# A change to a kernel

A Trainium2 kernel in raw Bass. Each change is traced through the code before it is run; then its result is given, and at the end why.

## The inputs

From the reference program:

~~~python
D_MODEL = 1024
BATCH = 1
SEQ = 512
DEPTH = 2
GRID_W = 64
CTX_LEN = 256
HEAD_DIM = 64
N_HEADS = D_MODEL // HEAD_DIM
A_HEADS = 3 * N_HEADS // 8
A_KV = 2
B_HEADS = N_HEADS // 4
C_HEADS = N_HEADS - A_HEADS - B_HEADS
C_KV = 2
MIX_WIDTH = N_HEADS * HEAD_DIM
WINDOW = 128
A_BLOCK = 128
NA_KH = 8
NA_KW = 16
NA_QCOLS = 16
NA_SLAB = NA_QCOLS + NA_KW
C_BLOCK = 128
FFN_HIDDEN = ((8 * D_MODEL + 3 * 256 - 1) // (3 * 256)) * 256
ROPE_THETA = 10000.0
EPS = 1e-6
NEG_INF = -1e30
_IN_WIDTHS = (A_HEADS * HEAD_DIM, A_KV * HEAD_DIM, A_KV * HEAD_DIM,
              B_HEADS * HEAD_DIM, B_HEADS * HEAD_DIM, B_HEADS * HEAD_DIM,
              C_HEADS * HEAD_DIM, C_KV * HEAD_DIM, C_KV * HEAD_DIM)
IN_WIDTH = sum(_IN_WIDTHS)
IN_SPLIT_POINTS = tuple(int(v) for v in np.cumsum(_IN_WIDTHS)[:-1])
kernel_name = 'hymba_style_diffusion_hybrid_block'
_drawn_inputs = setup_inputs
def setup_inputs(seed: int = 0) -> dict:
    key = jax.random.key(seed)
    ks = jax.random.split(key, 17)
    f32 = jnp.float32
    def nrm(k, shape, s):
        return jax.random.normal(k, shape, f32) * s
    return {
        'x': nrm(ks[0], (BATCH, SEQ, D_MODEL), 1.0),
        'c': nrm(ks[1], (BATCH, D_MODEL), 1.0),
        'ctx': nrm(ks[2], (BATCH, CTX_LEN, D_MODEL), 1.0),
        'c_ctx': nrm(ks[3], (D_MODEL,), 1.0),
        'w_mod': nrm(ks[4], (DEPTH, D_MODEL, 6 * D_MODEL), 0.5 * D_MODEL ** -0.5),
        'b_mod': nrm(ks[5], (DEPTH, 6 * D_MODEL), 0.01),
        'norm_attn': 1.0 + nrm(ks[6], (DEPTH, D_MODEL), 0.01),
        'norm_ffn': 1.0 + nrm(ks[7], (DEPTH, D_MODEL), 0.01),
        'w_in': nrm(ks[8], (DEPTH, D_MODEL, IN_WIDTH), D_MODEL ** -0.5),
        'qk_norm': 1.0 + nrm(ks[9], (DEPTH, 6, HEAD_DIM), 0.01),
        'sink': nrm(ks[10], (DEPTH, A_HEADS), 0.5),
        'rpb': nrm(ks[11], (DEPTH, B_HEADS, 2 * NA_KH - 1, 2 * NA_KW - 1), 0.1),
        'w_out': nrm(ks[12], (DEPTH, MIX_WIDTH, D_MODEL), MIX_WIDTH ** -0.5),
        'w_gate': nrm(ks[13], (DEPTH, D_MODEL, FFN_HIDDEN), D_MODEL ** -0.5),
        'w_up': nrm(ks[14], (DEPTH, D_MODEL, FFN_HIDDEN), D_MODEL ** -0.5),
        'w_down': nrm(ks[15], (DEPTH, FFN_HIDDEN, D_MODEL), FFN_HIDDEN ** -0.5),
    }
def setup_inputs(seed=0):
    import zlib
    import numpy as np
    out = dict(_drawn_inputs(seed))
    spreads = {}
    factors = {'b_mod': 4.519, 'norm_attn': 8.0, 'norm_ffn': 8.0, 'qk_norm': 8.0, 'sink': 8.0, 'rpb': 8.0}
    for name, (base, spread) in spreads.items():
        noise = np.random.default_rng([zlib.crc32(name.encode()), seed]).standard_normal(out[name].shape)
        drawn = base * np.exp(spread * noise) if base else spread * noise
        out[name] = __import__('jax').numpy.asarray(drawn.astype(out[name].dtype))
    for name, factor in factors.items():
        out[name] = (out[name] * factor).astype(out[name].dtype)
    return out
~~~

## The kernel

This version passes the check below. Parts that the changes do not touch are left out, as marked.

~~~python
from contextlib import ExitStack
import numpy as np
import concourse.bass as bass
from concourse import mybir
F32 = mybir.dt.float32
I32 = mybir.dt.int32
F32R = mybir.dt.float32r
F16 = mybir.dt.float16
BF16 = mybir.dt.bfloat16
ALU = mybir.AluOpType
ACT = mybir.ActivationFunctionType
AX_X = mybir.AxisListType.X
P = 128
D = 1024
KT = D // P
LAT, CTX = 512, 256
TOK = LAT + CTX
DEPTH = 2
GRID_W, ROWS = 64, 8
HD = 64
# ... lines 21 to 23 left out
SCALE = HD ** -0.5
NEG = -1e30
LAG = 3
SHIFT = 14 * float(np.log(2.0))
# ... lines 28 to 33 stand in the diff
UNITS_PER_LAYER = 16 + KT + sum(2 * n + KT for n in CHUNKS)
A0, B0, C0 = 0, 640, 1408
QKV = (
    [("v", 0, None, (A0 + 512, A0 + 576)), ("k", 3, 1, (A0 + 384, A0 + 448))]
# ... lines 38 to 47 left out
QK_UNITS = [j for j, (w, *_) in enumerate(QKV) if w[0] != "v"]
N_LOCAL = sum(w in ("kb", "qb") for w, *_ in QKV)
SLAB = [0, 8, 24, 32]
# ... lines 51 to 55 left out
def attention_steps(layer):
    out = []
    def latent(group, q0, kt, v0, o0):
        for i in range(3):
            for half in range(2):
                for qb in range(4):
                    lo, hi = (max(qb - 1, 0), min(qb + 2, 4)) if group == "A" else (0, 4)
# ... lines 63 to 86 left out
    for h in range(4):
        for cb in range(4):
            v0 = V_AT[2 + h // 2] + 64 * (h % 2)
            out.append(dict(group="B", q=Q_HEAD[4 + h // 2][h % 2], k=K_HEAD[6 + h // 2][h % 2], q0=128 * cb,
                            k0=ROWS * SLAB[cb], local=256,
# ... lines 92 to 109 left out
    before = [p for p in STEPS[:g] if p["layer"] == s["layer"]][-2:]
# ... lines 111 to 142 left out
BANK_AT = {item: i for i, item in enumerate(BANKS)}
def trunk(nc, x, c, ctx, c_ctx, w_mod, b_mod, norm_attn, norm_ffn, w_in, qk_norm, sink, rpb, w_out,
          w_gate, w_up, w_down, k_ident, k_pairs, k_swap, k_cos, k_sin, k_window, k_columns, out):
    inv_dram = nc.dram_tensor("inv_rows", [2, 2, TOK], F32, kind="Internal").ap()
    bias_dram = nc.dram_tensor("bias_rows", [DEPTH * 4 * 15, 16 * 48], F32, kind="Internal").ap()
    with ExitStack() as stack:
        at = [(nc.sbuf_base + 63) // 64 * 64]
        def place(name, shape, dt, where=None):
            size = (2 if dt in (F16, BF16) else 4) * int(np.prod(shape[1:]))
            addr = at[0] if where is None else where
            if where is None:
                at[0] += (size + 63) // 64 * 64
            return nc.alloc_sbuf_tensor_at(name, shape, dt, offset=addr)
        def sem(name):
            return stack.enter_context(nc.semaphore(name))
# ... lines 158 to 161 left out
        ident = place("ident", [P, P], F32)
        pair_ones = place("pair_ones", [P, P], F32)
        swap = place("swap", [P, P], F32)
        ones = place("ones", [P, P], F32)
        cos = place("cos", [P, LAT], F32)
        sin = place("sin", [P, LAT], F32)
        window = place("window", [P, 2, P], BF16)
        columns = place("columns", [P, 3, 32], F32)
        eps = place("eps", [P, 1], F32)
        root_first = place("root_first", [P, 1], F32)
# ... lines 172 to 175 left out
        score_scale = place("score_scale", [P, 3, DEPTH * 3], F32)
        v_max = place("v_max", [P, DEPTH * 4, 2], F32)
        v_scale = place("v_scale", [P, DEPTH * 4, 2], F32)
        turnstile = place("turnstile", [P, 1], F32)
        vecs = place("vecs", [P, P + N_ROWS], F32)
        silu_c = place("silu_c", [P, 2 * KT], F32)
# ... lines 182 to 185 left out
        sinks = place("sinks", [P, DEPTH * 6], F32)
        mod = place("mod", [P, DEPTH, N_MOD, 2], F32)
        gain = place("gain", [P, DEPTH, 2, KT, 2], F32)
        norm_at = at[0]
        sq = [place(f"sq{i}", [P, TOK], F32) for i in range(2)]
        root = place("root", [P, TOK], F32)
# ... lines 192 to 198 stand in the diff
        stat = place("stat", [P, 4, 96], F32, a0 + 30912)
        wide = place("wide", [P, 4, ROWS, 48], F32, a0 + 32448)
        o_sum = [place(f"o_sum{i}", [P, 4, HD], F32, a0 + 38592 + i * 1024) for i in range(2)]
        mod_row = [place(f"mod_row{i}", [4, P], F32, a0 + 40640 + i * 512) for i in range(2)]
        b0 = at[0]
        v = place("v", [P, 64 * 128], F16)
        ks = place("ks", [P, 8, 2, TOK], F16)
# ... lines 206 to 211 stand in the diff
        tokens = place("tokens", [P, 6, D], F32, b0)
        raw_q = [place(f"raw_q{i}", [P, TOK], F32, (c0, c0 + 3072, b0 + 40960)[i]) for i in range(3)]
        q_n = [place(f"q_n{i}", [P, LAT], F32, c0 + 6144 + i * 2048) for i in range(2)]
# ... lines 215 to 218 left out
        mod_rows = place("mod_rows", [2, MOD_FIRST * P], F32, c0 + 2048)
        mod_chunk = place("mod_chunk", [P, 8, 2 * P], F32, b0 + 49152)
        mod_acc = place("mod_acc", [P, 2, 2 * P], F32, b0 + 57344)
        silu_g = [place(f"silu_g{i}", [P, TOK], F32, c0 + i * 3072) for i in range(2)]
        prod = [place(f"prod{i}", [P, TOK], F32, c0 + 6144 + i * 3072) for i in range(2)]
        zeros = place("zeros", [P, 1, 64], F32, c0)
# ... lines 225 to 228 left out
        acc = [stack.enter_context(nc.psum_tensor(f"acc{i}", [P, 1024], F32)) for i in range(2)]
        side = stack.enter_context(nc.psum_tensor("side", [P, 1024], F32))
        small = stack.enter_context(nc.psum_tensor("small", [P, 512], F32))
        mod_ps = stack.enter_context(nc.psum_tensor("mod_ps", [P, 512], F32))
        inv_b = [inv, root]
        turned_at = [side[:, 0:512], side[:, 512:1024], mod_ps[:, :]]
# ... lines 235 to 241 stand in the diff
        inv_out = [sem(f"inv_out{i}") for i in range(2)]
        inv_in = [sem(f"inv_in{i}") for i in range(2)]
        mod_start_done, mod_rows_ready, mod_first = sem("mod_start_done"), sem("mod_rows_ready"), sem("mod_first")
        mod_chunk_in, mod_step, mod_sum, mod_late = sem("mod_chunk_in"), sem("mod_step"), sem("mod_sum"), sem("mod_late")
        vecs_in = sem("vecs_in")
        wide_in = sem("wide_in")
        out_in = sem("out_in")
        filled, zeros_set, passed = sem("filled"), sem("zeros_set"), sem("passed")
        hi_w, split_ready, unit_done = sem("hi_w"), sem("split_ready"), sem("unit_done")
        vec_ps, vec_ready, silu_c_ready = sem("vec_ps"), sem("vec_ready"), sem("silu_c_ready")
        masks_ready, sinks_ready = sem("masks_ready"), sem("sinks_ready")
        scale_step, rows_ready, scale_ps, scale_ready = sem("scale_step"), sem("rows_ready"), sem("scale_ps"), sem("scale_ready")
        t_ready, t_hi, t_lo = sem("t_ready"), sem("t_hi"), sem("t_lo")
        stack_in = [sem(f"stack_in{i}") for i in range(2)]
        v_step, v_scaled = sem("v_step"), sem("v_scaled")
        mod_ready, gain_ready = sem("mod_ready"), sem("gain_ready")
        xt_ps, xt_act, xt_dve = sem("xt_ps"), sem("xt_act"), sem("xt_dve")
        sq_ready, ssq_part, root_ready, inv_ready = sem("sq_ready"), sem("ssq_part"), sem("root_ready"), sem("inv_ready")
        inv_spread = sem("inv_spread")
        scaled_ready, h_hi, h_lo = sem("scaled_ready"), sem("h_hi"), sem("h_lo")
        qkv_copied, q_sq, q_ssq, q_root, q_inv = sem("qkv_copied"), sem("q_sq"), sem("q_ssq"), sem("q_root"), sem("q_inv")
        q_normed, q_swapped, q_cos_ready, q_sin_ready, q_ready = (
            sem("q_normed"), sem("q_swapped"), sem("q_cos_ready"), sem("q_sin_ready"), sem("q_ready"))
# ... lines 265 to 276 left out
        def u_in(l):
            return l * (UNITS_PER_LAYER + len(ATTN_MOD))
        def u_mod(n):
            return 16 + n
        def u_out(l):
            return u_in(l) + 16 + (len(ATTN_MOD) if l == 0 else 0)
# ... lines 283 to 286 left out
        def width(l):
            return TOK if l < DEPTH - 1 else LAT
# ... lines 289 to 298 left out
        def by_col(ap):
            return ap.rearrange("p (c r) -> p r c", r=ROWS)
        @block.sync
# ... lines 302 to 314 stand in the diff
                sp.wait_ge(split_ready, u - 1)
                sp.dma_start(raw_w[u % 2][:, :, :], w_mod[ll, :, P * m:P * m + P].rearrange("(k p) n -> p k n", p=P)
                             ).then_inc(raw_in[u % 2], 16)
            def inv_to_dram(l, j):
# ... lines 319 to 322 left out
                sp.wait_ge(q_row, i + 1)
                if i >= 2:
                    sp.wait_ge(inv_in[i % 2], 16 * 2 * (i // 2))
                rows = bass.AP(inv_dram.tensor, (i % 2) * 2 * TOK, [[P, 2 * w // P], [1, P]])
                sp.dma_start(rows, inv_row[i % 2][0:2 * w // P, :]).then_inc(inv_out[i % 2], 16)
            def inv_from_dram(l, j):
# ... lines 329 to 332 left out
                sp.wait_ge(inv_out[i % 2], 16 * (i // 2 + 1))
                if i % N_QK < 2:
                    sp.wait_ge(scaled_ready, (2 * l + 1) * KT)
                else:
                    sp.wait_ge(q_normed, i - 1)
                for half in range(2):
                    src = bass.AP(inv_dram.tensor, (i % 2) * 2 * TOK + half * w, [[0, 64], [1, w]])
                    sp.dma_start(inv_b[i % 2][64 * half:64 * half + 64, 0:w], src).then_inc(inv_in[i % 2], 16)
            def stack_up(l, j):
# ... lines 342 to 347 left out
                for half in range(2):
                    own = q_split[i % 2][64 * half:64 * half + 64]
                    for part in range(2):
                        if kind[0] == "q":
                            sp.dma_start(qs[64 * part:64 * part + 64, Q_HEAD[t][half], 0:w], own[:, part, 0:w]
                                         ).then_inc(stack_in[i % 2], 16)
                        else:
                            for row in range(2):
                                sp.dma_start(ks[64 * row:64 * row + 64, K_HEAD[t][half], part, :], own[:, part, :]
                                             ).then_inc(stack_in[i % 2], 16)
            for l in range(DEPTH):
                def load_out(j):
                    u = u_out(l) + j
                    sp.wait_ge(split_ready, u - 1)
                    for half in range(2):
                        rows = raw_w[u % 2][64 * half:64 * half + 64]
                        for k0, n, r0, step in ((0, 3, 192 * half, 64), (3, 2, 384 + 64 * half, 128), (5, 3, 640 + 192 * half, 64)):
                            src = bass.AP(w_out.tensor, (l * D + r0) * D + P * j, [[D, 64], [step * D, n], [1, P]])
                            sp.dma_start(rows[:, k0:k0 + n, :], src).then_inc(raw_in[u % 2], 16)
                for j, (_, _, _, cols) in enumerate(QKV):
                    u = u_in(l) + j
                    if u >= 2:
                        sp.wait_ge(split_ready, u - 1)
                    for half in range(2):
# ... lines 372 to 377 stand in the diff
                stack_up(l, 8)
                inv_to_dram(l, 12)
                stack_up(l, 9)
                inv_from_dram(l, 12)
                if l == 0:
                    load_mod(0)
                    load_mod(1)
                    sp.wait_ge(bias_rows_in, 16)
# ... lines 386 to 401 left out
                def load_bias(h, r):
                    src = bass.AP(bias_dram.tensor, ((l * 4 + h) * 15 + 7 - r) * 768, [[48, 16], [768, ROWS], [1, 48]])
# ... lines 404 to 445 left out
        def _(pool):
# ... lines 447 to 460 left out
            for l in range(DEPTH):
# ... lines 462 to 496 left out
                def take_output(k):
# ... lines 498 to 510 left out
                    else:
                        pool.tensor_tensor(o[:, 4:6, s["o"]:s["o"] + 2 * HD].rearrange("p t (h d) -> p t h d", h=2),
                                           o_sum[gk % 2][:, :, :].rearrange("p (t h) d -> p t h d", h=2),
                                           r.rearrange("p (t h) d -> p t h d", h=2), ALU.mult).then_inc(o_ready, 1)
# ... lines 515 to 526 left out
                for ch, n in enumerate(CHUNKS):
# ... lines 528 to 531 left out
                    with pool.Fori(0, KT // 2) as d:
                        for s in range(2):
                            u = u_down(l, ch) + s
                            split(s, n, d * 16 + (raw_at(l, ("down", ch), None) + 16), d * 2 + (u - 1), d * 2 + (u + 1))
# ... lines 536 to 541 stand in the diff
            pe.wait_ge(ctx_in, 16)
            for k in range(KT):
                if k >= 2:
                    pe.wait_ge(xt_act if k % 2 == 0 else xt_dve, k // 2)
                for t in range(6):
                    mm = pe.transpose(acc[k % 2][:, P * t:P * t + P], tokens[:, t, P * k:P * k + P], ident[:, :])
                mm.then_inc(xt_ps, 1)
            pe.wait_ge(rows_ready, 1)
            pe.transpose(side[:, 0:N_ROWS], rows_s[:, :], ident[0:N_ROWS, 0:N_ROWS]).then_inc(scale_ps, 1)
# ... lines 551 to 561 left out
            def modulation(n):
                free_bank(("m", n))
                ps = turned_at[BANK_AT["m", n] % 3]
                if n:
                    pe.wait_ge(mod_row_ready, n)
                    pe.matmul(ps[:, P:P + 2], mod_row[(n - 1) % 2][:, :], fold[:, :], start=True, stop=True).then_inc(mod_turned, 1)
# ... lines 568 to 572 left out
                pe.wait_ge(split_ready, u + 1)
                for part in range(2):
                    for k in range(KT):
                        mm = pe.matmul(ps[0:4, 0:P], silu4[:, k, :], split_w[u % 2][:, part, k, :],
# ... lines 577 to 590 stand in the diff
                    pe.wait_ge(scale_ready, 1)
                pe.wait_ge(ssq_part, (nu + 1) * N_ADD)
                for t in range(w // P):
                    pe.matmul(side[:, TOK + t:TOK + t + 1], inv[:, P * t:P * t + P], ones[:, 0:1], start=(t == 0), stop=False)
                pe.wait_ge(sq_ready, (nu + 1) * KT)
                for t in range(w // P):
                    mm = pe.matmul(side[:, TOK + t:TOK + t + 1], sq[(KT - 1) % 2][:, P * t:P * t + P], ones[:, 0:1],
                                   start=False, stop=(t == w // P - 1))
                mm.then_inc(ssq_done, 1)
            def spread_inverse(nu, w):
                pe.wait_ge(inv_ready, nu + 1)
                for t in range(w // P):
                    mm = pe.matmul(side[:, P * t:P * t + P], norm_inv[:, t:t + 1].broadcast_to((P, P)), ident[:, :],
                                   start=True, stop=True)
                mm.then_inc(inv_spread, 1)
            def dense_tile(slot, k, n, moving, w):
                for part in (0, 1, 2):
                    for a, b in ((0, 512), (512, TOK))[:1 if w == LAT else 2]:
                        mm = pe.matmul(acc[slot][:, a:b], split_w[slot][:, part == 2, k, :],
                                       moving[:, part == 1, k, a:b],
                                       start=(k == 0 and part == 0), stop=(k == n - 1 and part == 2))
                if k == n - 1:
                    mm.then_inc(unit_done, 1)
# ... lines 614 to 618 left out
            def dense_pair(w, each_k):
                for k in range(KT + LAG):
                    if k < KT:
                        each_k(k)
                        dense_tile(0, k, KT, act, w)
                    if k >= LAG:
                        dense_tile(1, k - LAG, KT, act, w)
            for l in range(DEPTH):
                if l == 0:
                    pe.wait_ge(silu_c_ready, 1)
                    pe.wait_ge(vec_ready, 1)
# ... lines 630 to 642 stand in the diff
                    kind, t, _, _ = QKV[j]
                    slot = (u_in(l) + j) % 2
                    if kind[0] == "v" and v_before(j):
                        pe.wait_ge(v_ready, l * 4 + v_before(j))
                    if kind[0] == "v":
                        pe.wait_ge(qkv_copied, l * 16 + j + 1)
                        src = raw_q[j % 3]
                        if kind == "v":
                            for i in range(6):
                                mm = pe.transpose(side[:, P * i:P * i + P], src[:, P * i:P * i + P], ident[:, :])
                        else:
                            pe.wait_ge(q_row, l * N_QK + qk_before(j))
                            for i in range(8):
                                a = ROWS * SLAB[i // 2] + P * (i % 2)
                                pe.transpose(side[:, P * i:P * i + P], src[:, a:a + P], ident[:, :])
                            for i in range(2):
                                mm = pe.transpose(mod_ps[:, 256 + P * i:256 + P * i + P], src[:, LAT + P * i:LAT + P * i + P], ident[:, :])
                        mm.then_inc(v_ps, 1)
                    else:
                        pe.wait_ge(q_sq, l * N_QK + qk_before(j) + 1)
                        if l == 0 and qk_before(j) == 0:
                            pe.wait_ge(consts_in, N_CONST * 16)
# ... lines 665 to 670 left out
                        for t in range(tiles):
                            c = t
                            mm = pe.matmul(mod_ps[:, c:c + tiles + 1:tiles], sq[slot][:, P * t:P * t + P],
                                           pair_ones[:, 0:P:64], start=True, stop=True)
                        mm.then_inc(q_ssq, 1)
                def turn_inv(j):
# ... lines 677 to 681 left out
                    pe.transpose(mod_ps[0:n, 32:32 + P], inv_tok[i % 2][:, 0:n], ident[:, :]).then_inc(q_turned, 1)
                def after_norm(j):
# ... lines 684 to 689 left out
                    pe.matmul(small[:, 0:LAT], swap[:, :], q_n[i % 2][:, :], start=True, stop=True).then_inc(q_swapped, 1)
                for j in range(16):
                    if j < 16:
                        u = u_in(l) + j
# ... lines 694 to 699 left out
                            pe.wait_ge(xt_act, 4)
                            pe.wait_ge(xt_dve, 4)
                        else:
# ... lines 703 to 709 stand in the diff
                    after_norm(j - 3)
                    after_copy(j - 1)
                def score(g):
# ... lines 713 to 738 left out
                    for at_, k0, size, first in pieces:
# ... lines 740 to 742 left out
                        mm = pe.matmul(out_, q, ks[:, s["k"], 1, k0:k0 + size], start=False, stop=not masks)
                        for b, which in masks:
                            a = at_ + P * (b - first)
                            mm = pe.matmul(acc[g % 2][:, a:a + P], ident16[:, :], window[:, which, :],
                                           start=False, stop=b == masks[-1][0])
                    mm.then_inc(scores, 1)
                def turn(g):
# ... lines 750 to 752 left out
                    for c, (a, b) in enumerate(s["chunks"], c0_):
# ... lines 754 to 756 left out
                        for t in range(a, b, P):
                            mm = pe.transpose(turned_at[BANK_AT["p", c] % 3][:, t - a:t - a + P], prob[g % 3][:, 1 + t:1 + t + P], ident[:, :])
                        mm.then_inc(prob_ps, 1)
                def weigh(g):
# ... lines 761 to 769 left out
                    for t, vc in enumerate(s["v"]):
                        pe.matmul(small[:, at_:at_ + 128], prob_t[g % 4][:, 0, P * t:P * t + P], v[:, 2 * vc:2 * vc + 128],
                                  start=(t == 0), stop=False)
                        mm = pe.matmul(small[:, at_:at_ + HD], prob_t[g % 4][:, 1, P * t:P * t + P], v[:, 2 * vc:2 * vc + HD],
# ... lines 774 to 792 left out
                def outputs_to_features(m):
                    if m >= 2:
                        pe.wait_ge(ot_lo, l * KT + m - 1)
                    for t in range(n_t):
                        mm = pe.transpose((side, acc[1])[m % 2][:, P * t:P * t + P], o[:, t, P * m:P * m + P], ident[:, :])
# ... lines 798 to 813 left out
                for ch, n in enumerate(CHUNKS):
                    f0 = sum(CHUNKS[:ch])
                    pe.wait_ge(resid, 32 * l + KT * (ch + 1) - 1)
                    def late_modulation():
                        for a in range(2):
                            for b in range(2):
                                mm = pe.matmul(small[:, 2 * a + b:2 * a + b + 1], mod_acc[:, b, P * a:P * a + P],
# ... lines 821 to 857 left out
            for t in range(4):
                pe.wait_ge(resid, 32 * DEPTH)
                if t >= 2:
                    pe.wait_ge(y_act if t % 2 == 0 else y_dve, t // 2)
                for k in range(KT):
                    mm = pe.transpose(acc[t % 2][:, P * k:P * k + P], x_t[:, k, P * t:P * t + P], ident[:, :])
# ... lines 864 to 870 stand in the diff
                sc.dma_start(rows_c[2 * KT:N_ROWS, 64 * half:64 * half + 64], qk_norm.rearrange("l g d -> (l g) d")
                             ).then_inc(vecs_in, 16)
            for l in range(DEPTH):
                r = 64 * l
# ... lines 875 to 891 stand in the diff
                sc.wait_ge(xt_ps, k + 1)
                sc.activation(x_t[:, k, :], acc[0][:, 0:TOK], ACT.Copy).then_inc(xt_act, 1)
            def squares(nu, w, ready):
                for k in range(KT):
                    ready(k)
                    if k == 0:
                        if nu % 2:
                            sc.wait_ge(q_normed, N_QK * (nu // 2 + 1))
                        elif nu:
                            sc.wait_ge(scaled_ready, nu * KT)
                    elif k >= 3:
                        sc.wait_ge(ssq_part, nu * N_ADD + k - 2)
                    elif nu % 2:
                        sc.wait_ge(q_ssq, N_QK * (nu // 2 + 1))
                    elif nu:
                        sc.wait_ge(ssq_done, nu)
                    dst = sq[k % 2] if k else inv
                    sc.activation(dst[:, 0:w], x_t[:, k, 0:w], ACT.Square).then_inc(sq_ready, 1)
            def take_norm_root(nu, w):
                sc.wait_ge(ssq_done, nu + 1)
                if nu:
# ... lines 913 to 920 stand in the diff
                                          bias=mod[:, l, 3 * KT * (nu % 2) + k, b:b + 1])
                    i.then_inc(h_hi, 1)
            for l in range(DEPTH):
                def ready(k, l=l):
                    if l == 0:
                        sc.wait_ge(xt_act if k % 2 == 0 else xt_dve, k // 2 + 1)
                        if k == 0:
# ... lines 928 to 943 stand in the diff
                    i = l * N_QK + qk_before(j)
                    w = TOK if QKV[j][0][0] == "k" else width(l)
                    n = 2 * w // P
# ... lines 947 to 949 left out
                    sc.activation(root_tok[i % 2][:, 0:n], mod_ps[:, 0:n], ACT.Sqrt, bias=eps[:, 0:1],
                                  scale=1.0 / HD).then_inc(q_root, 1)
                def take_row(j):
# ... lines 953 to 959 left out
                    sc.activation(inv_row[i % 2][0:n, :], mod_ps[0:n, 32:32 + P], ACT.Copy).then_inc(q_row, 1)
                def round_high(j):
# ... lines 962 to 968 left out
                    sc.activation(q_split[i % 2][:, 0, 0:w], q_raw[i % 2][:, 0:w], ACT.Copy).then_inc(t_hi, 1)
                for j in range(16):
                    take_root(j - 1)
                    if j < 16:
                        kind, t, _, _ = QKV[j]
                        slot = (u_in(l) + j) % 2
# ... lines 975 to 980 stand in the diff
                            sc.wait_ge(v_scaled, vi + 1)
                        if j >= 3 and QKV[j - 3][0][0] == "v":
                            sc.wait_ge(v_ps, l * 4 + v_before(j - 2))
                        elif j >= 3:
                            sc.wait_ge(q_normed, l * N_QK + qk_before(j - 2))
                        if kind == "vb":
                            sc.activation(by_col(raw[:, 0:LAT]), acc[slot][:, 0:LAT].rearrange("p (r c) -> p r c", r=ROWS), ACT.Copy, scale=vs)
                            sc.activation(raw[:, LAT:TOK], acc[slot][:, LAT:TOK], ACT.Copy, scale=vs).then_inc(qkv_copied, 1)
                        elif kind == "v":
                            sc.activation(raw[:, 0:w], acc[slot][:, 0:w], ACT.Copy, scale=vs).then_inc(qkv_copied, 1)
                        else:
                            sc.activation(raw[:, 0:w], acc[slot][:, 0:w], ACT.Copy).then_inc(qkv_copied, 1)
# ... lines 993 to 1000 left out
                def softmax(g):
# ... lines 1002 to 1006 left out
                    src = acc[g % 2][:, SINK_COL:SINK_COL + 1 + n] if s["sink"] else acc[g % 2][:, 0:n]
                    sc.activation(prob[g % 3][:, 1 - s["sink"]:1 + n], src, ACT.Exp, bias=stat[:, 1, i:i + 1],
                                  scale=score_scale[:, 0, gi:gi + 1], accum_out=stat[:, 2, i:i + 1]).then_inc(exps, 1)
                def take_modulation(n):
                    ps = turned_at[BANK_AT["m", n] % 3]
# ... lines 1012 to 1075 left out
            for t in range(0, 4, 2):
                sc.wait_ge(y_ps, t + 1)
                sc.activation(tokens[:, t, :], acc[0][:, :], ACT.Copy).then_inc(y_act, 1)
        @block.vector
        def _(ve):
# ... lines 1081 to 1083 left out
            ve.tensor_copy(vecs[:, :], small[:, 0:P + N_ROWS]).then_inc(vec_ready, 1)
# ... lines 1085 to 1088 left out
            ve.tensor_scalar(row_max[0:N_ROWS, 1:2], row_max[0:N_ROWS, 0:1], 2.0 ** -11, 2.0 ** -30, ALU.mult, ALU.max).then_inc(scale_step, 1)
# ... lines 1090 to 1092 left out
            ve.wait_ge(filled, 2)
            ve.tensor_scalar(rows_s[:, :], ones[0:N_ROWS, :], row_max[0:N_ROWS, 2:3], None, ALU.mult).then_inc(rows_ready, 1)
            for k in range(1, KT, 2):
                ve.wait_ge(xt_ps, k + 1)
# ... lines 1097 to 1106 stand in the diff
                ve.scalar_tensor_tensor(out=gain[:, l, which, :, :], in0=mod[:, l, m0:m0 + KT, :], scalar=1.0, in1=g,
                                        op0=ALU.add, op1=ALU.mult).then_inc(gain_ready, 1)
            ve.wait_ge(vec_ready, 1)
            ve.wait_ge(silu_c_ready, 1)
            by_k = silu_c[:, :].rearrange("p (b k) -> p k b", b=2)
# ... lines 1112 to 1114 left out
            ve.tensor_tensor(fold[:, :], ident[0:4, 0:2], ident[0:4, 2:4], ALU.add).then_inc(silu_split, 1)
            def add_square(nu, k, w):
                ve.wait_ge(sq_ready, nu * KT + k + 1)
                if k >= 2:
                    ve.wait_ge(ssq_part, nu * N_ADD + k - 1)
                ve.tensor_tensor(inv[:, 0:w], inv[:, 0:w], sq[k % 2][:, 0:w], ALU.add).then_inc(ssq_part, 1)
            for k in range(1, KT - 1):
                add_square(0, k, TOK)
            def finish_scales():
                ve.wait_ge(consts_in, N_CONST * 16)
                ve.tensor_copy(ident16[:, :], ident[:, :])
                ve.tensor_copy(window[:, :, :], window32[:, :, :]).then_inc(masks_ready, 1)
# ... lines 1127 to 1129 left out
                ve.scalar_tensor_tensor(out=isig, in0=pairs[:, :, 0:1], scalar=1.0 / SCALE, in1=pairs[:, :, 1:2],
                                        op0=ALU.mult, op1=ALU.mult).then_inc(scale_ready, 1)
# ... lines 1132 to 1134 left out
                ve.tensor_scalar(score_scale[:, 2, :], score_scale[:, 0, :], -1.0, None, ALU.mult).then_inc(scale_ready, 1)
                for l in range(DEPTH):
                    ve.tensor_scalar(sinks[:, 6 * l:6 * l + 6], sinks[:, 6 * l:6 * l + 6], score_scale[:, 1, 3 * l:3 * l + 1], None,
                                     ALU.mult).then_inc(sinks_ready, 1)
                g = vecs[:, P + 2 * KT:P + N_ROWS]
                ve.tensor_tensor(g, g, q_scale[:, 2 * KT:N_ROWS], ALU.mult).then_inc(scale_ready, 1)
                ve.wait_ge(sinks_ready, DEPTH)
                ve.wait_ge(scale_ready, 5)
            def normed(nu, l, w):
                ve.wait_ge(root_ready, nu + 1)
# ... lines 1145 to 1158 stand in the diff
                    for b, a0_, a1_ in parts(w):
                        i = ve.scalar_tensor_tensor(out=act[:, 1, k, a0_:a1_], in0=scaled[k % 2][:, a0_:a1_],
                                                    scalar=mod[:, l, 3 * KT * (nu % 2) + k, b:b + 1],
# ... lines 1162 to 1167 stand in the diff
                        i = ve.scalar_tensor_tensor(out=scaled[k % 2][:, a0_:a1_], in0=x_t[:, k, a0_:a1_],
# ... lines 1169 to 1175 stand in the diff
                for b, a0_, a1_ in parts(w):
                    i = ve.scalar_tensor_tensor(out=xk[:, a0_:a1_], in0=acc[slot][:, a0_:a1_], scalar=gate_tile[:, b:b + 1],
                                                in1=xk[:, a0_:a1_], op0=ALU.mult, op1=ALU.add)
                i.then_inc(resid, 1)
            for l in range(DEPTH):
                w = width(l)
                normed(2 * l, l, TOK)
                def take_values(j):
# ... lines 1184 to 1186 left out
                    slot = (u_in(l) + j) % 2
                    if kind[0] == "v":
# ... lines 1189 to 1192 left out
                        pieces = [(0, 12, side[:, :])] if kind == "v" else [(0, 16, side[:, :]), (16, 20, mod_ps[:, 256:])]
                        out_ = v[:, 128 * b0_:128 * (b0_ + nb)].rearrange("p (b s d) -> p b s d", s=2, d=HD)
                        for b_, e_, ps in pieces:
                            mm = ve.tensor_copy(out_[:, b_:e_, 0, :], ps[:, 0:(e_ - b_) * HD].rearrange("p (b d) -> p b d", d=HD))
                        mm.then_inc(v_hi, 1)
                        ve.wait_ge(v_hi, l * 4 + i + 1)
                        for b_, e_, ps in pieces:
                            mm = ve.tensor_tensor(out_[:, b_:e_, 1, :], ps[:, 0:(e_ - b_) * HD].rearrange("p (b d) -> p b d", d=HD),
# ... lines 1201 to 1365 left out
                for ch, n in enumerate(CHUNKS):
# ... lines 1367 to 1404 left out
                    if ch == len(CHUNKS) - 1 and l < DEPTH - 1:
                        for j in range(KT):
                            ve.wait_ge(unit_done, u_down(l, ch) + j + 1)
                            residual(j % 2, x_t[:, j, :], l, mod[:, l, 5 * KT + j, :], w)
# ... lines 1409 to 1411 left out
                    with ve.Fori(0, KT // 2) as d:
                        for s in range(2):
                            ve.wait_ge(unit_done, d * 2 + (u_down(l, ch) + s + 1))
                            residual(s, x_t[:, bass.ds(d * 2 + s, 1), :].rearrange("p a t -> p (a t)"), l,
                                     mod[:, l, bass.ds(d * 2 + (5 * KT + s), 1), :].rearrange("p a t -> p (a t)"), w)
                if l == 0:
                    ve.wait_ge(mod_sum, FT)
                    m = N_FFN_MOD - 2
                    ve.tensor_tensor(mod[:, 1, m:m + 2, :], small[:, 0:4].rearrange("p (a b) -> p a b", b=2),
                                     vecs[:, 64 + m:66 + m].rearrange("p (m a) -> p m a", a=1).broadcast_to((P, 2, 2)),
                                     ALU.add).then_inc(mod_late, 1)
                    ve.wait_ge(mod_late, FT)
                    ve.wait_ge(mod_step, 16 * FT)
                    gains(1, 0)
                    gains(1, 1)
            for t in range(1, 4, 2):
# ... lines 1428 to 1434 stand in the diff
    p = np.arange(P)
    ident = np.eye(P, dtype=f)
    pairs = (p[:, None] // 64 == p[None, :] // 64).astype(f)
    swap = (p[:, None] == (p[None, :] ^ 32)).astype(f)
# ... lines 1439 to 1441 left out
    cos = np.ascontiguousarray(np.cos(ang).astype(f).T[p % 32])
    sin = np.ascontiguousarray(np.sin(ang).astype(f).T[p % 32] * np.where(p % 64 < 32, f(-1), f(1))[:, None])
    i = np.arange(P)
    window = np.stack([np.where(i[None, :] >= i[:, None], 0, NEG), np.where(i[None, :] <= i[:, None], 0, NEG)], 1).astype(f)
    columns = np.zeros((P, 3, 32), f)
    for cb in (0, 1, 3):
# ... lines 1448 to 1451 left out
        columns[:, VARIANT[cb]] = np.where(ok, 0, NEG)
    return {"k_ident": ident, "k_pairs": pairs, "k_swap": swap, "k_cos": cos, "k_sin": sin.astype(f),
# ... lines 1454 to 1470 left out
~~~

## The check

Each version is built for the chip and then run in the instruction-level simulator with its race detector on. The run must end, and the outputs must be finite and agree with the reference within bounds. A version can fail by a data race, a semaphore race, a deadlock, NaN or inf, wrong values, a read of memory that it has not written, or a refusal by the build. The simulator fills memory that was never written with NaN and refuses most reads of bytes that still belong to an earlier tile.

## Change 1, to the kernel above

~~~diff
--- before.py
+++ after.py
@@ -28,6 +28,8 @@
 SINK_COL = 127
 N_MOD = 6 * KT
 MOD_FIRST = 2 * KT
+N_START = 4
+START_TILES = KT // N_START
 N_FFN_MOD = 2 * FT
 N_ADD = KT - 2
 ATTN_MOD = [(0, m) for m in range(MOD_FIRST, N_MOD)] + [(1, m) for m in range(N_FFN_MOD, N_MOD)]
@@ -192,7 +194,7 @@
         inv = place("inv", [P, TOK], F32)
         a0 = at[0]
         act = place("act", [P, 2, KT, TOK], F32R)
-        mod_start = [place(f"mod_start{i}", [P, 8, 4 * P], F32, a0 + i * 16384) for i in range(3)]
+        mod_start = [None] * N_START
         prob = [place(f"prob{i}", [P, TOK + 4], F32, a0 + i * 3136) for i in range(3)]
         prob_t = [place(f"prob_t{i}", [P, 2, TOK], F16, a0 + (9408, 12480, 15552, 41664)[i]) for i in range(4)]
         bias = [place(f"bias{i}", [P, 3, 256], F32, a0 + 18624 + i * 3072) for i in range(4)]
@@ -206,6 +208,8 @@
         qs = place("qs", [P, 16, TOK], F16)
         window32 = place("window32", [P, 2, P], F32, b0 + 45056)
         inv_row = [place(f"inv_row{i}", [12, P], F32, b0 + 46080 + i * 512) for i in range(2)]
+        for i, where in enumerate((a0, b0 + 24576, b0 + 47104, b0)):
+            mod_start[i] = place(f"mod_start{i}", [P, 8, 4 * P], F32, where)
         c0 = at[0]
         o = place("o", [P, 6, D], F32)
         hidden = place("hidden", [P, 2, 8, TOK], F32R, b0)
@@ -235,7 +239,8 @@
         consts_in, zero_in, rows_in, bias_rows_in = sem("consts_in"), sem("zero_in"), sem("rows_in"), sem("bias_rows_in")
         x_in, ctx_in = sem("x_in"), sem("ctx_in")
         raw_in = [sem(f"raw_in{i}") for i in range(2)]
-        mod_start_in = [sem(f"mod_start_in{i}") for i in range(3)]
+        mod_start_in = [sem(f"mod_start_in{i}") for i in range(N_START)]
+        ident_in = sem("ident_in")
         ssq_done, mod_row_ready, mod_turned = sem("ssq_done"), sem("mod_row_ready"), sem("mod_turned")
         q_turned, q_row, silu_split = sem("q_turned"), sem("q_row"), sem("silu_split")
         mod_taken = sem("mod_taken")
@@ -302,13 +307,24 @@
         def _(sp):
             sp.dma_start(tokens[:, 0:4, :], x[0].rearrange("(t p) d -> p t d", p=P)).then_inc(x_in, 16)
             sp.dma_start(tokens[:, 4:6, :], ctx[0].rearrange("(t p) d -> p t d", p=P)).then_inc(ctx_in, 16)
-            sp.wait_ge(vecs_in, N_VECS * 16)
-            for i in range(MOD_FIRST // 4):
-                if i >= 3:
-                    sp.wait_ge(mod_start_done, i - 2)
-                sp.dma_start(mod_start[i % 3][:, :, :],
-                             w_mod[0, :, 512 * i:512 * i + 512].rearrange("(k p) n -> p k n", p=P)
-                             ).then_inc(mod_start_in[i % 3], 16)
+            def load_start(i):
+                n = START_TILES * P
+                for s in range(2):
+                    sp.dma_start(mod_start[i][:, :, s * n:s * n + n],
+                                 w_mod[0, :, D * s + n * i:D * s + n * i + n].rearrange("(k p) n -> p k n", p=P)
+                                 ).then_inc(mod_start_in[i], 16)
+            for i in range(N_START - 1):
+                load_start(i)
+            for dst, src in ((pair_ones, k_pairs), (swap, k_swap), (cos, k_cos), (sin, k_sin)):
+                sp.dma_start(dst[:, :], src[:, :]).then_inc(consts_in, 16)
+            sp.dma_start(window32[:, :, :], k_window[:, :, :]).then_inc(consts_in, 16)
+            sp.dma_start(columns[:, :, :], k_columns[:, :, :]).then_inc(consts_in, 16)
+            sp.dma_start(sinks[:, :], bass.AP(sink.tensor, 0, [[0, P], [1, DEPTH * 6]])).then_inc(consts_in, 16)
+            sp.wait_ge(xt_ps, KT)
+            load_start(N_START - 1)
+            n_rows = DEPTH * 4 * 15
+            sp.wait_ge(zeros_set, 1)
+            sp.dma_start(bias_dram.rearrange("a (b c) -> a b c", c=64), zeros[0:n_rows, :, :].broadcast_to((n_rows, 12, 64))).then_inc(zero_in, 16)
             def load_mod(n):
                 ll, m = ATTN_MOD[n]
                 u = u_mod(n)
@@ -372,6 +388,10 @@
                         sp.dma_start(raw_w[u % 2][:, :, 64 * half:64 * half + 64],
                                      w_in[l, :, cols[half]:cols[half] + 64].rearrange("(k p) n -> p k n", p=P)
                                      ).then_inc(raw_in[u % 2], 16)
+                    if u == 1:
+                        sp.wait_ge(zero_in, 16)
+                        sp.dma_start(bass.AP(bias_dram.tensor, 1, [[768, n_rows], [49, 16], [1, 31]]),
+                                     bass.AP(rpb.tensor, 0, [[31, n_rows], [0, 16], [1, 31]])).then_inc(bias_rows_in, 16)
                     inv_to_dram(l, j - 5)
                     stack_up(l, j - 8)
                     inv_from_dram(l, j - 5)
@@ -536,6 +556,7 @@
         @block.tensor
         def _(pe):
             pe.wait_ge(vecs_in, N_VECS * 16)
+            pe.wait_ge(ident_in, 16)
             pe.transpose(small[:, 0:P], rows_v[:, :], ident[:, :])
             pe.transpose(small[:, P:P + N_ROWS], rows_c[:, :], ident[0:N_ROWS, 0:N_ROWS]).then_inc(vec_ps, 1)
             pe.wait_ge(x_in, 16)
@@ -577,14 +598,20 @@
                                        start=(part == 0 and k == 0), stop=(part == 1 and k == KT - 1))
                 mm.then_inc(unit_done, 1)
             def first_modulations(i):
-                pe.wait_ge(mod_start_in[i % 3], 16 * (i // 3 + 1))
-                if i >= 2:
-                    pe.wait_ge(mod_rows_ready, i - 1)
-                ps = (small, mod_ps)[i % 2]
+                pe.wait_ge(mod_start_in[i], 32)
+                if i:
+                    pe.wait_ge(mod_rows_ready, i)
                 for k in range(KT):
-                    mm = pe.matmul(ps[0:2, :], silu_c[:, k::KT], mod_start[i % 3][:, k, :],
+                    mm = pe.matmul(small[0:2, :], silu_c[:, k::KT], mod_start[i][:, k, :],
                                    start=(k == 0), stop=(k == KT - 1))
                 mm.then_inc(mod_start_done, 1)
+            def turn_first_modulations(i):
+                pe.wait_ge(mod_rows_ready, i + 1)
+                if i:
+                    pe.wait_ge(mod_ready, i)
+                for a in range(2 * START_TILES):
+                    mm = pe.transpose(mod_ps[:, 2 * a:2 * a + 2], mod_rows[:, 512 * i + P * a:512 * i + P * a + P], ident[0:2, 0:2])
+                mm.then_inc(mod_first, 1)
             def sum_squares(nu, w):
                 if nu == 0:
                     pe.wait_ge(filled, 2)
@@ -630,13 +657,16 @@
                     first_modulations(0)
                 sum_squares(2 * l, TOK)
                 if l == 0:
-                    for i in range(1, MOD_FIRST // 4):
-                        first_modulations(i)
-                    pe.wait_ge(mod_rows_ready, MOD_FIRST // 4)
-                    for m in range(MOD_FIRST):
-                        mm = pe.transpose(mod_ps[:, 2 * m:2 * m + 2], mod_rows[:, P * m:P * m + P], ident[0:2, 0:2])
-                    mm.then_inc(mod_first, 1)
+                    turn_first_modulations(0)
                 spread_inverse(2 * l, TOK)
+                if l == 0:
+                    first_modulations(1)
+                def in_tile(k):
+                    if l == 0 and k in (1, 3, 5):
+                        turn_first_modulations((k + 1) // 2)
+                    if l == 0 and k in (2, 4):
+                        first_modulations(k // 2 + 1)
+                    pe.wait_ge(h_lo, 2 * l * KT + k + 1)
                 def after_copy(j):
                     if not 0 <= j < 16:
                         return
@@ -703,7 +733,7 @@
                             pe.wait_ge(resid, 32 * l)
                         if j == 0:
                             pe.wait_ge(split_ready, u + 2)
-                            dense_pair(TOK, lambda k: pe.wait_ge(h_lo, 2 * l * KT + k + 1))
+                            dense_pair(TOK, in_tile)
                         elif j >= 2:
                             dense(u % 2, 8, act, TOK if QKV[j][0][0] != "q" else width(l),
                                   lambda k: turn_inv(j - 2) if k == 4 else None)
@@ -864,7 +894,7 @@
                 mm.then_inc(y_ps, 1)
         @block.scalar
         def _(sc):
-            sc.dma_start(ident[:, :], k_ident[:, :]).then_inc(vecs_in, 16)
+            sc.dma_start(ident[:, :], k_ident[:, :]).then_inc(ident_in, 16)
             sc.dma_start(rows_c[0:KT, :], c[0].rearrange("(k p) -> k p", p=P)).then_inc(vecs_in, 16)
             sc.dma_start(rows_c[KT:2 * KT, :], c_ctx.rearrange("(k p) -> k p", p=P)).then_inc(vecs_in, 16)
             for half in range(2):
@@ -875,17 +905,6 @@
                 sc.dma_start(rows_v[r:r + 48, :], b_mod[l].rearrange("(k p) -> k p", p=P)).then_inc(vecs_in, 16)
                 sc.dma_start(rows_v[r + 48:r + 56, :], norm_attn[l].rearrange("(k p) -> k p", p=P)).then_inc(vecs_in, 16)
                 sc.dma_start(rows_v[r + 56:r + 64, :], norm_ffn[l].rearrange("(k p) -> k p", p=P)).then_inc(vecs_in, 16)
-            for dst, src in ((pair_ones, k_pairs), (swap, k_swap), (cos, k_cos), (sin, k_sin)):
-                sc.dma_start(dst[:, :], src[:, :]).then_inc(consts_in, 16)
-            sc.dma_start(window32[:, :, :], k_window[:, :, :]).then_inc(consts_in, 16)
-            sc.dma_start(columns[:, :, :], k_columns[:, :, :]).then_inc(consts_in, 16)
-            sc.dma_start(sinks[:, :], bass.AP(sink.tensor, 0, [[0, P], [1, DEPTH * 6]])).then_inc(consts_in, 16)
-            sc.wait_ge(zeros_set, 1)
-            n_rows = DEPTH * 4 * 15
-            sc.dma_start(bias_dram.rearrange("a (b c) -> a b c", c=64), zeros[0:n_rows, :, :].broadcast_to((n_rows, 12, 64))).then_inc(zero_in, 16)
-            sc.wait_ge(zero_in, 16)
-            sc.dma_start(bass.AP(bias_dram.tensor, 1, [[768, n_rows], [49, 16], [1, 31]]),
-                         bass.AP(rpb.tensor, 0, [[31, n_rows], [0, 16], [1, 31]])).then_inc(bias_rows_in, 16)
             sc.wait_ge(vec_ready, 1)
             sc.activation(silu_c[:, :], vecs[:, P:P + 2 * KT], ACT.Silu).then_inc(silu_c_ready, 1)
             for k in range(0, KT, 2):
@@ -913,8 +932,10 @@
                     sc.wait_ge(inv_ready, nu)
                 sc.activation(norm_root[:, 0:w // P], side[:, TOK:TOK + w // P], ACT.Sqrt, bias=eps[:, 0:1],
                               scale=1.0 / D).then_inc(root_ready, 1)
-            def shifted(nu, l, w):
+            def shifted(nu, l, w, ahead=None):
                 for k in range(KT):
+                    if ahead:
+                        ahead(k)
                     sc.wait_ge(scaled_ready, nu * KT + k + 1)
                     for b, a0_, a1_ in parts(w):
                         i = sc.activation(act[:, 0, k, a0_:a1_], scaled[k % 2][:, a0_:a1_], ACT.Identity,
@@ -928,16 +949,17 @@
                             sc.wait_ge(filled, 2)
                     else:
                         sc.wait_ge(resid, 32 * l - KT + k + 1)
-                if l:
-                    sc.activation(root_first[:, :], eps[:, 0:1], ACT.Sqrt)
+                if l == 0:
+                    sc.wait_ge(filled, 2)
+                sc.activation(root_first[:, :], eps[:, 0:1], ACT.Sqrt)
                 squares(2 * l, TOK, ready)
+                def take_rows(i):
+                    sc.wait_ge(mod_start_done, i + 1)
+                    sc.activation(mod_rows[:, 512 * i:512 * i + 512], small[0:2, :], ACT.Copy).then_inc(mod_rows_ready, 1)
+                if l == 0:
+                    take_rows(0)
                 take_norm_root(2 * l, TOK)
-                if l == 0:
-                    for i in range(MOD_FIRST // 4):
-                        sc.wait_ge(mod_start_done, i + 1)
-                        sc.activation(mod_rows[:, 512 * i:512 * i + 512], (small, mod_ps)[i % 2][0:2, :],
-                                      ACT.Copy).then_inc(mod_rows_ready, 1)
-                shifted(2 * l, l, TOK)
+                shifted(2 * l, l, TOK, lambda k: take_rows(k // 2 + 1) if l == 0 and k in (0, 2, 4) else None)
                 def take_root(j):
                     if not 0 <= j < 16 or QKV[j][0][0] == "v":
                         return
@@ -975,6 +997,8 @@
                         raw = raw_q[j % 3]
                         w = TOK if kind[0] != "q" else width(l)
                         sc.wait_ge(unit_done, u_in(l) + j + 1)
+                        if u_in(l) + j == 0:
+                            sc.wait_ge(zero_in, 16)
                         if kind[0] == "v":
                             vi = l * 4 + v_before(j)
                             vs = v_scale[:, vi, 0:1]
@@ -1097,10 +1121,18 @@
                 ve.tensor_copy(x_t[:, k, :], acc[1][:, 0:TOK]).then_inc(xt_dve, 1)
             ve.wait_ge(scale_ps, 1)
             ve.tensor_copy(q_scale[:, :], side[:, 0:N_ROWS]).then_inc(scale_ready, 1)
-            def modulations(n, l, m0, m1):
-                b = vecs[:, 64 * l + m0:64 * l + m1].rearrange("p (m a) -> p m a", a=1).broadcast_to((P, m1 - m0, 2))
-                ps = mod_ps[:, 2 * m0:2 * m1].rearrange("p (m a) -> p m a", a=2)
-                ve.tensor_tensor(mod[:, l, m0:m1, :], ps, b, ALU.add).then_inc(mod_ready, 1)
+            def modulations(i):
+                two = dict(s=2, a=2)
+                k0, k1 = START_TILES * i, START_TILES * (i + 1)
+                b = vecs[:, 0:MOD_FIRST].rearrange("p (s k a) -> p s k a", s=2, a=1)[:, :, k0:k1, :].broadcast_to((P, 2, START_TILES, 2))
+                ps = mod_ps[:, 0:4 * START_TILES].rearrange("p (s k a) -> p s k a", **two)
+                ve.tensor_tensor(mod[:, 0, 0:MOD_FIRST, :].rearrange("p (s k) a -> p s k a", s=2)[:, :, k0:k1, :], ps, b,
+                                 ALU.add).then_inc(mod_ready, 1)
+                ve.wait_ge(mod_ready, i + 1)
+                g = vecs[:, 48 + k0:48 + k1].rearrange("p (m a) -> p m a", a=1).broadcast_to((P, START_TILES, 2))
+                ve.scalar_tensor_tensor(out=gain[:, 0, 0, k0:k1, :], in0=mod[:, 0, KT + k0:KT + k1, :], scalar=1.0, in1=g,
+                                        op0=ALU.add, op1=ALU.mult).then_inc(gain_ready, 1)
+                ve.wait_ge(gain_ready, i + 1)
             def gains(l, which):
                 m0 = KT * (1 + 3 * which)
                 g = vecs[:, 64 * l + 48 + KT * which:64 * l + 56 + KT * which].rearrange("p (m a) -> p m a", a=1).broadcast_to((P, KT, 2))
@@ -1145,14 +1177,10 @@
                 if nu:
                     ve.wait_ge(inv_spread, nu)
                 ve.reciprocal(norm_inv[:, 0:w // P], norm_root[:, 0:w // P]).then_inc(inv_ready, 1)
-                if nu == 0:
-                    ve.wait_ge(mod_first, 1)
-                    modulations(0, 0, 0, MOD_FIRST)
-                    ve.wait_ge(mod_ready, 1)
-                    gains(0, 0)
                 ve.wait_ge(inv_spread, nu + 1)
-                ve.wait_ge(gain_ready, [1, 2, 4, 4][nu])
-                if nu == 0:
+                if nu:
+                    ve.wait_ge(gain_ready, N_START + (1 if nu == 1 else 3))
+                else:
                     ve.wait_ge(xt_act, 4)
                 def lo(k):
                     ve.wait_ge(h_hi, nu * KT + k + 1)
@@ -1162,6 +1190,11 @@
                                                     in1=act[:, 0, k, a0_:a1_].bitcast(F32), op0=ALU.add, op1=ALU.subtract)
                     i.then_inc(h_lo, 1)
                 for k in range(KT):
+                    if nu == 0 and k % START_TILES == 0:
+                        if k:
+                            lo(k - 1)
+                        ve.wait_ge(mod_first, k // START_TILES + 1)
+                        modulations(k // START_TILES)
                     if k >= 2:
                         ve.wait_ge(h_lo, nu * KT + k - 1)
                     for b, a0_, a1_ in parts(w):
@@ -1169,7 +1202,7 @@
                                                     scalar=gain[:, l, nu % 2, k, b:b + 1], in1=side[:, a0_:a1_],
                                                     op0=ALU.mult, op1=ALU.mult)
                     i.then_inc(scaled_ready, 1)
-                    if k:
+                    if k and (nu or k % START_TILES):
                         lo(k - 1)
                 lo(KT - 1)
             def residual(slot, xk, l, gate_tile, w):
@@ -1428,7 +1461,7 @@
                 ve.wait_ge(y_ps, t + 1)
                 ve.tensor_copy(tokens[:, t, :], acc[1][:, :]).then_inc(y_dve, 1)
 N_ROWS = 2 * KT + DEPTH * 6
-N_VECS = 5 + 3 * DEPTH
+N_VECS = 4 + 3 * DEPTH
 N_CONST = 7
 def shape_constants():
     f = np.float32
~~~

### Trace

1. The diff, in order.
   - Constants: `N_START = 4`, `START_TILES = 2`.
   - `mod_start` grows from 3 buffers at a0 to 4, placed at a0, b0+24576, b0+47104 and b0.
   - Semaphores: four `mod_start_in`, plus a new `ident_in`.
   - Sync queue: `load_start` issues two DMAs per buffer. The seven constant DMAs, the `zeros` DMA and the rpb DMA move here from the scalar queue.
   - Tensor: an `ident_in` wait; `first_modulations` uses only `small`; `turn_first_modulations` writes `mod_ps`; `in_tile` interleaves both with the first dense pair.
   - Scalar: `take_rows` is spread over `shifted`, the `root_first` Sqrt also runs at l=0, and a `zero_in` wait is added.
   - Vector: `modulations(i)` forms two tiles of shift, scale and gain at a time. The `gain_ready` thresholds and `lo` order change. `N_VECS` drops by one.

2. Counts. `vecs_in` formerly took ident, two `rows_c` loads, two halves and 3 per layer: 11. Without ident it is 10 = 4+6, as `N_VECS` says. `consts_in` gets pair_ones, swap, cos, sin, window32, columns and sinks: 7 = `N_CONST`. Each `mod_start_in[i]` gets 2×16, and the wait is for 32, the full total of both DMAs. No partial count can satisfy it.

3. Who reads `ident` without its old guard? The PE waits `ident_in` before the first transpose, and `vec_ps` follows on that engine. The vector copy into `vecs` comes after the transposes, and the `fold` line comes after `vec_ready`. The wait ahead of that copy is in left-out lines, as are any Pool reads.

4. Space. A `mod_start` buffer is 8·512·4 = 16384 bytes.
   - `tokens` is b0..b0+24576 and `raw_q[2]` is b0+40960..44032. `window32` ends at b0+46080 and `inv_row` at b0+47104.
   - `mod_start1` is b0+24576..40960 and `mod_start2` is b0+47104..63488, inside `qs`, which ends at b0+65536. Neither meets an early live printed buffer.
   - `mod_start3` is b0..b0+16384, on top of `tokens`. Could it overwrite tokens still being transposed? `sp.wait_ge(xt_ps, KT)` precedes it, and the eighth increment is on the last transpose. The PE completes matmuls in program order, so all reads are over.
   - `mod_start0` lies under `act[:, 0, 0..5]`. Scalar writes those after `take_rows(0)`, which waits `mod_start_done` 1. The vector half starts at a0+24576, clear of it.
   - The new buffers are read for the last time before `dense_tile(0, 7, ...)` raises `unit_done`. Values and stacked K/Q writes come from copied units, hence later.

5. `zeros` is c0..c0+256 and `mod_rows` c0+2048..c0+10240. `raw_q[0]` (c0..3072) overlaps both. Removing scalar's early `zeros_set` wait and moving the zero DMA could expose a read of zeros during the first raw copy. The line `if u_in(l) + j == 0: sc.wait_ge(zero_in, 16)` closes that. `mod_rows` is last read by `turn_first_modulations(3)` in `in_tile(5)`, ahead of the `unit_done` the copy waits for. The address of `scaled` is not printed. If it lay over `mod_rows`, the new interleaving would matter; this cannot be judged.

6. PE/scalar/vector run, first trip.
   - PE: `first_modulations(0)` makes `mod_start_done` 1, then `sum_squares`.
   - Scalar: squares, `take_rows(0)` gives `mod_rows_ready` 1, then the root.
   - PE: `turn_first_modulations(0)` needs `mod_rows_ready` 1 and gives `mod_first` 1. It then spreads the inverse, and `first_modulations(1)` gives `mod_start_done` 2.
   - Scalar k=0: `take_rows(1)` passes, `mod_rows_ready` 2, waits `scaled_ready` 1.
   - Vector k=0: `mod_first` 1, `modulations(0)`, scaled 0. k=1: scaled 1, `lo(0)`. k=2: `lo(1)` first, then `mod_first` 2.

7. Is there a cycle at k=1..2? PE `in_tile(0)` waits h_lo 1, given by `lo(0)`. `in_tile(1)` turns group 1 with `mod_rows_ready` 2 and `mod_ready` 1 both met, giving `mod_first` 2. It then waits h_lo 2. `lo(1)` needs h_hi 2 from scalar k=1, which has no `ahead` work. `in_tile(2)` runs `first_modulations(2)` (`mod_rows_ready` ≥ 2) before waiting for h_lo 3, and scalar k=2 waits for exactly that `mod_start_done` 3. No cycle.

8. Middle and last trips. `in_tile(3)` turns group 2 after scalar's k=2 `take_rows` and vector's `mod_ready` 2. Vector k=4 does `lo(3)` and needs `mod_first` 3, met. `in_tile(4)` gives `mod_start_done` 4 for scalar k=4, and `in_tile(5)` gives `mod_first` 4 for vector k=6. `lo` runs once for each of 0..7: at k=1,3,5,7 at the end, at k=2,4,6 at the start, then `lo(7)`. The h_lo count ends at 8.

9. The first dense pair also needs `split_ready` 2. Sync must first pass `xt_ps` 8 and `zeros_set`; neither depends on the dense pair in printed code. At u==1 it waits only for its own zero DMA, and the rpb DMA follows, so the overlapping DRAM writes stay ordered.

10. PSUM. `small` is rewritten by `first_modulations(i)` only after `mod_rows_ready` i, and at i=0 after `vec_ready`. `mod_ps` is rewritten after `mod_ready` i. Per the Trainium skill's PSUM page, engines must be kept apart by bank and quadrant; these waits do so. The later `q_ssq` matmuls into `mod_ps` follow h_lo 8, which follows vector's `modulations(3)`. `after_norm` uses `small` after `mod_rows_ready` 4 was waited for. The interleaved groups start in banks other than `acc`, so no `first_mm` clears the open dense groups.

11. Values. `load_start(i)` takes columns 256i..256i+255 of shift and of scale. `mod_rows` block a=0,1 is shift tile 2i+a; a=2,3 is scale tile 2i+a−2. `mod_ps[:, 0:8]` viewed (s=2, k=2, a=2) matches `mod[:, 0, 0:16]` viewed (s k), k0:k1. Bias `vecs[:, 0:16]` viewed (s=2, k=8) sliced alike is right, and gain uses `vecs[:, 48+k0:...]`, norm_attn of layer 0. The bias operand has three free dims (8, 1, 0 steps), within a tensor_tensor's 3-D pattern. Only one input is in PSUM.

12. Same-engine reads: `mod` to gain waits `mod_ready` i+1, gain to scaled waits `gain_ready` i+1. Does vector's `modulations(1)` touch `mod` while scalar reads bias tiles 0 and 1? The bytes differ, and `lo(1)` has already waited h_hi 2.

13. `gain_ready`: 4 from the start, then gains(0,1) makes 5, and gains(1,0), gains(1,1) make 7. Waits are 5 for nu=1 and 7 for nu=2,3. The old table was 1, 2, 4, 4, so each threshold shifts by 3. Waits on `mod_ready` or `mod_first` in left-out lines cannot be seen.

14. `root_first` at l=0 reads `eps`; `sc.wait_ge(filled, 2)` was put before it. The following Square/Copy/Identity work is unaffected in value.

15. Weighing: no printed line gives a fault. The riskiest new access is the `mod_start3` load over `tokens`, closed by `sp.wait_ge(xt_ps, KT)`. Next is the raw copy over `zeros`, closed by the `zero_in` wait. The remaining risk is the hidden placement of `scaled` and hidden waits. The forecast is a pass.

Verdict before the run: it passes the check (chance of passing: 80 in 100).

### Result

The version passed the check. It also gave the right result on a Trainium2 chip.

## Why change 1 passed

A near version failed with a data race:

~~~text
RaceCondition: Single-core race (core 0)
WRITE(window32_109) without proper synchronization with prior op WRITE(mod_start2_114) that updates mod_start_in2 to 16, but this WRITE only waited on mod_start_in2 >= 0. Both are SDMA packets (numbered per (queue, engine) ring, over the whole run, in the order their producers registered them): prior is packets on HWDGE queue of SP (qSPDynamicHW) engines 0,1,2,3,4,5,6,7,8,9,10,11,12,13,14,15 (#6 on engine 0); current is packets on HWDGE queue of SP (qSPDynamicHW) engines 0,1,2,3,4,5,6,7,8,9,10,11,12,13,14,15 (#12 on engine 0): same ring (engine 0), but no packet from #6 up to (not including) # [cut]
[cut]
~~~

From that version to this one:

~~~diff
--- before.py
+++ after.py
@@ -209,5 +209,5 @@
         window32 = place("window32", [P, 2, P], F32, b0 + 45056)
         inv_row = [place(f"inv_row{i}", [12, P], F32, b0 + 46080 + i * 512) for i in range(2)]
-        for i, where in enumerate((a0, b0 + 24576, b0 + 40960, b0)):
+        for i, where in enumerate((a0, b0 + 24576, b0 + 47104, b0)):
             mod_start[i] = place(f"mod_start{i}", [P, 8, 4 * P], F32, where)
         c0 = at[0]
~~~

`load_start(2)` and the `window32` load now stand on the same sync queue with no wait between them: `sp.dma_start(window32[:, :, :], k_window[:, :, :])` follows the three early `load_start` calls with only the loads of `pair_ones`, `swap`, `cos` and `sin` between. The DMA page states that two DMAs on one queue are not ordered in their writes, so only disjoint bytes keep this legal.

The line that makes them disjoint is `enumerate((a0, b0 + 24576, b0 + 47104, b0))`. A `mod_start` buffer takes 8·512·4 = 16384 bytes, so `mod_start2` covers b0+47104 to b0+63488. `window32` covers b0+45056 to b0+46080, and the two `inv_row` buffers end at b0+47104, exactly where it begins.

The near version used `b0 + 40960`, giving b0+40960 to b0+57344, which holds all of `window32`. Its message names that pair: the `window32` write against the `mod_start2` write that brings `mod_start_in2` to 16, with the later write having waited only for `mod_start_in2 >= 0`. By the addresses, `raw_q[2]` and `inv_row` also lay inside that range; no message speaks of them.

The fourth buffer does reuse live bytes, those of `tokens`. `sp.wait_ge(xt_ps, KT)` holds its load until all eight groups of transposes are done.

The trace in hindsight. The forecast was right. Step 4 decided it: it placed `window32`, `inv_row` and `mod_start2` in bytes and found them apart, which is the very overlap the near version had. It did not say that those loads share a queue without a wait, and step 15 ranked `mod_start3` over `tokens` as riskiest instead. Step 4 also omitted `mod_chunk` (b0+49152) and `mod_acc` (b0+57344), which lie in the range of `mod_start2`; their first writes are in left-out lines. Steps 3, 5 and 13 left doubts on unseen lines: other readers of `ident`, the place of `scaled`, and further waits on `mod_ready` or `mod_first`. The pass shows no fault from these in the simulator, and the chip run gave the right result.

To carry over. When loads are moved onto one DMA queue and a buffer is placed by hand, list the byte range of every destination loaded without a wait between and check that they are disjoint, since a shared queue does not order their writes.
